# A change to a kernel

A Trainium2 kernel in Tile. Each change is traced through the code before it is run; then its result is given, and at the end why.

## The inputs

From the reference program:

~~~python
D_MODEL = 1024
BATCH = 1
SEQ = 256
DEPTH = 2
DEC_BATCH = 1
DEC_SEQ = 1024
PAST_LEN = 256
GRID_W = 64
N_EVEN = (DEPTH + 1) // 2
N_ODD = DEPTH // 2
EPS = 1e-6
ROPE_BASE = 10000.0
NEG_INF = -1e30
Q_BLOCK = 128
A_HEADS = 16
A_KV_HEADS = 4
A_HEAD_DIM = 64
A_WIDTH = A_HEADS * A_HEAD_DIM
A_KV_WIDTH = A_KV_HEADS * A_HEAD_DIM
WINDOW = 128
BLOCK = 128
B_HEADS = 4
B_HEAD_DIM = 256
B_WIDTH = B_HEADS * B_HEAD_DIM
B_CHUNK = 64
B_CONV = 3
C_HEADS = 16
C_NOPE = 64
C_ROPE = 32
C_VDIM = 64
C_Q_RANK = 384
C_KV_RANK = 256
C_WIDTH = C_HEADS * C_VDIM
AB_SIZES = [A_WIDTH, A_KV_WIDTH, A_KV_WIDTH, A_WIDTH, B_WIDTH, B_WIDTH, B_WIDTH, B_WIDTH, B_WIDTH, 4 * B_HEADS]
AB_IN = sum(AB_SIZES)
AB_SPLITS = [sum(AB_SIZES[:i + 1]) for i in range(len(AB_SIZES) - 1)]
C_SIZES = [C_Q_RANK, C_KV_RANK, C_ROPE, C_WIDTH]
C_IN = sum(C_SIZES)
C_SPLITS = [sum(C_SIZES[:i + 1]) for i in range(len(C_SIZES) - 1)]
kernel_name = "hybrid_dit_swa_mlstm_mla_step"
F32 = jnp.float32
~~~

The reference program's inputs, by name, type and shape:

~~~text
x_prompt: float32 [1, 256, 1024]
x_sample: float32 [1, 1024, 1024]
cache_a_k: float32 [1, 1, 256, 4, 64]
cache_a_v: float32 [1, 1, 256, 4, 64]
state_b_mem: float32 [1, 1, 2, 4, 256, 256]
state_b_norm: float32 [1, 1, 2, 4, 256]
state_b_max: float32 [1, 1, 2, 4]
cache_c_kv: float32 [1, 1, 256, 256]
cache_c_krope: float32 [1, 1, 256, 32]
c: float32 [1, 1024]
c_ctx: float32 [1024]
norm_g: float32 [2, 1024]
w_mod: float32 [2, 1024, 3072]
b_mod: float32 [2, 3072]
w_in_ab: float32 [1, 1024, 7696]
sink_a: float32 [1, 16]
conv_b: float32 [1, 3, 2048]
gate_bias_b: float32 [1, 16]
norm_b: float32 [1, 1024]
w_out_ab: float32 [1, 2048, 1024]
w_in_c: float32 [1, 1024, 1696]
q_norm_c: float32 [1, 384]
w_qb_c: float32 [1, 384, 1536]
kv_norm_c: float32 [1, 256]
w_kvb_c: float32 [1, 256, 2048]
w_out_c: float32 [1, 1024, 1024]
final_norm: float32 [1024]
~~~

## The kernel

This version passes the check below. Parts that the changes do not touch are left out, as marked.

~~~python
import itertools
import re
from contextlib import ExitStack
from functools import partial
import numpy as np
import concourse.bass as bass
import concourse.tile as tile
from concourse import mybir
F32 = mybir.dt.float32
F32R = mybir.dt.float32r
BF16 = mybir.dt.bfloat16
AF = mybir.ActivationFunctionType
# ... lines 13 to 22 left out
KD = D // 128
# ... lines 24 to 82 left out
class Kern:
# ... lines 84 to 105 left out
    def t(self, pool, shape, dt, tag, bufs=None):
        return pool.tile(shape, dt, tag=tag, name=self.nm(tag), **({"bufs": bufs} if bufs else {}))
    def set_psum(self, **banks):
# ... lines 109 to 112 left out
        for p in reversed(list(self.psum)):
            self.psum[p] = self.psum.pop(p)
# ... lines 115 to 124 left out
    def dma(self, out, in_):
        f = lambda a: a.bitcast(F32) if a.dtype == F32R else a
        self.nc.sync.dma_start(f(out), f(in_))
# ... lines 128 to 130 left out
    K = Kern(tc, I, O, dbg)
    with ExitStack() as ctx:
        K.const = ctx.enter_context(tc.tile_pool(name="const", bufs=1))
        K.dram = ctx.enter_context(tc.tile_pool(name="dram", bufs=1, space=DRAM))
        K.left = lambda n: tc.alloc_tile_pool(name=n, bufs=1, side="left", reuse_waits="tile")
        K.right = lambda n: tc.alloc_tile_pool(name=n, bufs=1, side="right", reuse_waits="tile")
        K.set_psum(S=6, T=2)
# ... lines 138 to 141 left out
def pipelined(gens, ahead):
    waiting = []
    for g in gens:
        for use in g:
            waiting.append(use)
            if len(waiting) > ahead:
                waiting.pop(0)()
            yield
    for use in waiting:
        use()
class Flow:
# ... lines 153 to 156 left out
    def step(self):
        for f in self.due.pop(self.now, ()):
            f()
    def drain(self):
        while self.due:
# ... lines 162 to 165 left out
    K.ident = c.tile([128, 128], F32, tag="ident", name="ident")
    K.small = c.tile([128, 5, 128], F32, tag="small", name="small")
# ... lines 168 to 170 left out
    K.vpad = unit[:, 1:5].rearrange("p (a e) -> p a e", a=2)
    K.sel = [unit[:, 1:3], unit[:, 0:2]]
    K.mhalf = c.tile([128, 1], F32, tag="mhalf", name="mhalf")
    nc.vector.memset(K.mhalf, -0.5)
class Startup:
    def __init__(self, K, sp, first, after):
        c = K.const
        self.K, self.sp, self.first, self.after = K, sp, first, after
        self.units = first.fn(first.w)
        first.w[:], after.w[:] = [None] * KD, [None] * KD
        K.condT = c.tile([128, 16], F32, tag="condT", name="condT")
        K.gcol = c.tile([128, 16], F32, tag="gcol", name="gcol")
        K.cw = c.tile([128, 3, 16], F32, tag="cw", name="cw")
        K.modd = [K.t(K.dram, [2, 3 * D], F32, f"modd{l}") for l in range(2)]
        ab = c.tile([128, 2, 2, 8], F32, tag="AB0", name="AB0")
        self.ab = ab.rearrange("p i c k -> p i k c")
        K.Bm, K.A = [ab[:, 0], None], [ab[:, 1], None]
# ... lines 188 to 193 left out
    def run(self, order, room):
        K, nc = self.K, self.K.nc
        self.G = room
        self.by = dict(a=nc.scalar, v=nc.vector, p=nc.gpsimd)
        K.flow = self
# ... lines 199 to 201 left out
        while self.kept or self.last:
            if not self.kept:
                self.kept, self.last = self.last, []
            self.kept.pop(0)()
        K.flow = None
# ... lines 207 to 218 left out
        K = self.K
        K.nc.vector.scalar_tensor_tensor(K.condT, self.th, 1.0, self.cols[:, 0:16], ALU.add, ALU.mult)
        K.condP = cond_cols(K, self.sp)
# ... lines 222 to 237 left out
    def ask(self, b, a):
        b.ask()
        self.wf[b, a] = b.wf.pop(0)
# ... lines 241 to 247 left out
        self.K.nc.scalar.activation(jk, self.x[t], AF.Square, accum_out=ss)
# ... lines 249 to 298 left out
    def C(self, q):
# ... lines 300 to 322 left out
    def t(self, ci, k, by):
        K, t, cd = self.K, self.xT[ci][:, k, :], 0 if ci < 2 else 1
        self.scaled(by, t, t, K.A[0][:, cd, k:k + 1], K.Bm[0][:, cd, k:k + 1])
# ... lines 326 to 342 left out
    def v(self, ci, j):
        u = self.units[3 * j + ci]
        u.done(u.ps)
        taken, before = self.kept.pop(), len(self.kept)
# ... lines 347 to 350 left out
def mod_steps(K, p, blocks, ahead, width=512):
# ... lines 352 to 354 left out
    def ask():
        if parts:
            l, f, k = parts.pop(0)
            w = K.t(p, [128, width], F32, "mw", ahead)
# ... lines 359 to 368 left out
    for _ in range(ahead):
        ask()
    late = None
    for l, f in blocks:
        acc = K.t(p, [128, 2, width], F32, "macc", 2)
        for k in range(KD):
            w = asked.pop(0)
# ... lines 376 to 382 left out
            if late and k == 5:
                late()
                late = None
            yield
        late = partial(total, l, f, acc)
    if late:
        late()
# ... lines 390 to 401 left out
        K.A[1], K.Bm[1] = [K.const.tile([128, 2, 8], F32, tag=f"{n}1", name=f"{n}1") for n in "AB"]
# ... lines 403 to 446 left out
class DenseBlock:
    def __init__(self, K, wp, cols, fn, bufs, width, src="w_in_ab"):
        self.K, self.wp, self.cols, self.fn, self.bufs, self.width = K, wp, cols, fn, bufs, width
# ... lines 450 to 452 left out
        K, F, a = self.K, sum(n for _, n in self.cols), 2 * self.asked
# ... lines 454 to 460 left out
    def split(self):
        K, F, wf = self.K, sum(n for _, n in self.cols), self.wf.pop(0)
# ... lines 463 to 467 left out
    def load(self):
        while len(self.w) < KD:
# ... lines 470 to 492 left out
        self.K, self.w, self.fs, self.F, self.h, self.l, self.done, self.across = K, w, fs, F, h, l, done, across
# ... lines 494 to 497 left out
        K = self.K
# ... lines 499 to 509 left out
        K = self.K
# ... lines 511 to 533 left out
        K = self.K
# ... lines 535 to 545 left out
def weave(main, n, side, total, lag=0):
    spent = 0
    for i in range(n):
        next(main, None)
        while spent * n < (i + 1 - lag) * total:
            spent += next(side, total)
    for _ in side:
        pass
class Dense:
# ... lines 555 to 559 left out
    def stream(self, n, step=0):
        for _ in range(n):
            b = self.blocks.pop(0)
# ... lines 563 to 565 left out
            for cost in b.run():
                self.t += cost if step else 0
                while step and self.t >= step:
                    next(self.mods, None)
                    self.t -= step
                yield cost
    def units(self, n):
        for _ in range(n):
            b = self.cur = self.blocks.pop(0)
# ... lines 575 to 582 left out
    def pump(self, now):
# ... lines 584 to 592 left out
        if b.wf and len(b.w) < 2 * b.bufs - KD and now >= b.when[0]:
            b.when.pop(0)
# ... lines 595 to 597 left out
def gate_row(K, p, l, cd, tag="gate"):
# ... lines 599 to 608 left out
def hT_chunk(K, l, ci, xs_tiles, tmp_pool):
# ... lines 610 to 612 left out
    A, B = K.A[l], K.Bm[l]
# ... lines 614 to 628 left out
def norm_x(K, pool, x, bufs=5):
# ... lines 630 to 644 left out
def rope(K, pool, ps, P, tok0, N, tab, rot, eng=None):
# ... lines 646 to 653 left out
def split_out(K, pool, src, P, N, scale, dh, dl, eng=None):
# ... lines 655 to 680 left out
def split_to(K, pool, src, P, N, scale, dh, dl, l=None, eng=None):
# ... lines 682 to 702 left out
def silu2_out(K, pool, ps, N, dst, tag="sz_th"):
# ... lines 704 to 708 left out
def layer_ab(K):
# ... lines 710 to 717 left out
    d["aT"] = [dram([KD, 128, 128], F32, f"aT{t}") for t in range(NT)]
# ... lines 719 to 724 left out
    K.hTh, K.hTl = [], []
    for ci, (t0, N) in enumerate(CHUNKS):
        K.hTh.append(hp.tile([128, KD, N], F32R, tag=f"hh{ci}", name=f"hTh{ci}"))
        K.hTl.append(hp.tile([128, KD, N], F32R, tag=f"hl{ci}", name=f"hTl{ci}"))
# ... lines 729 to 737 left out
    start = Startup(K, sp, blocks.pop(0), blocks[0])
# ... lines 739 to 743 left out
        K.cvp = right("conv")
    gp = tp = None
    K.set_psum(T=3, S=5)
    with K.tc.manual_schedule():
        start.run(STARTUP, room)
    K.set_psum(S=6, T=2)
# ... lines 750 to 757 left out
    K.tp = gtp = left("gtmp")
# ... lines 759 to 765 left out
    K.tp = tp
    K.y1 = [K.t(K.dram, [128, D], F32, f"y1_{t}") for t in range(NT)]
    K.y2 = [K.t(K.dram, [128, D], F32, f"y2_{t}") for t in range(NT)]
# ... lines 769 to 771 left out
    K.wat = {}
    def release():
        for pool in (stage, tp, wp):
            pool.release()
        K.ring = None
# ... lines 777 to 788 left out
        K.early = [partial(ask, 2)]
        late = [14, 15, 0, 1]
        return place_wout(K, hp, w, wt, p, late, 4, [(k, half) for half in range(2) for k in late])
    def outputs():
        return out_steps(K, at, Attention.ORDER, wt, lambda tt: gate[0 if tt < 8 else 1], lambda tt: x_src(K, tt),
                          lambda tt: ((d["bT"][tt], 0, 5), (d["bT"][tt], 5, 8, d["aT"][tt], 0, 2)), lambda tt: K.y1[tt], first)
    K.set_psum(S=3, mm=3, T=2)
    bp = left("mls")
    K.flow = Flow()
    with K.tc.manual_schedule():
        K.pairs = True
        beside_memory(K, bp, dense, 23, 230)
        K.pairs, K.spread = False, True
        bp.release()
        gp.release()
        K.set_psum(D=2, mm=3, V=1)
# ... lines 805 to 809 left out
        begin, steps = outputs()
        beside_attention(K, ap, dense, place_wout(K, hp, w, wt, stage, [8, 9, 10, 11, 12, 13], 3, bufs=2), first, steps,
                         release)
    K.flow = None
    ap.release()
    K.set_psum(S=5, T=3)
    p = left("wo2")
    wt, splits = load_wout(K, p, w, range(2, 8), early)
    for _ in steps:
        if splits:
            splits.pop(0)()
    assert not splits
    while opened:
        opened.pop().release()
    K.lat = right("hT1")
    hp = K.hp1 = right("hT2")
    K.hTh, K.hTl = [], []
    for ci, (t0, N) in enumerate(CHUNKS):
        hp = K.hp1 if ci else K.lat
        K.hTh.append(hp.tile([128, KD, N], F32R, tag=f"hh{ci}", name=f"h1Th{ci}"))
        K.hTl.append(hp.tile([128, KD, N], F32R, tag=f"hl{ci}", name=f"h1Tl{ci}"))
    wp = K.w1 = right("w1")
    sp = right("cst")
    K.cblocks = c_blocks(K)
    K.cblocks[0].load()
    xst = []
    for tt in range(NT):
        if tt in (0, 8):
            gate = gate_row(K, p, 0, tt // 8)
        y = out_tile(K, p, [(d["aT"][tt], 2, 5), (d["aT"][tt], 5, 8)], wt, gate, K.y1[tt], 3)
# ... lines 840 to 849 left out
        self.K, self.src = K, src
# ... lines 851 to 859 left out
def place_wout(K, p, src, wt, stage, ks, lag, order=None, bufs=4):
# ... lines 861 to 877 left out
def load_wout(K, p, src, ks, early):
    nc = K.nc
    K.wbufs = 2 * len(ks) + 1
# ... lines 881 to 885 left out
    def split(i):
        wf = wfs.pop(0)
# ... lines 888 to 892 left out
def out_tile(K, p, srcs, wt, gate, res, nk, each=None, xb=1, fast=False):
# ... lines 894 to 968 left out
        t0, N = CHUNKS[ci]
# ... lines 970 to 978 left out
    K.sink = ap.tile([128, 16], F32, tag="sink", name="sink")
    K.dma(K.sink, K.I["sink_a"].to_broadcast([128, 16]))
    K.mask = ap.tile([128, 768], F32, tag="mask", name="mask")
# ... lines 982 to 986 left out
        split_to(K, K.tp, ps, 128, N, None, dh, dl, l=K.sc(K.tp, [128, 512], F32R, "so_l"))
    def q_done(ci, j, ps):
        t0, N = CHUNKS[ci]
# ... lines 990 to 992 left out
        t0, N = CHUNKS[ci]
# ... lines 994 to 998 left out
class Attention:
    ORDER = (0, 1, 2, 8, 3, 4, 5, 9, 6, 7)
    LEAD = 12
    def __init__(self, K, ap):
        self.K, self.ap = K, ap
# ... lines 1004 to 1007 left out
        self.use, self.score, self.ask = {}, {}, {}
        for G in self.G:
            G.t0, G.t1 = t, t + len(G.kbs) - 1
            for i in range(len(G.kbs)):
                self.use[t + i] = G, i
# ... lines 1013 to 1041 left out
    def run(self, pump, extra):
        K, flow = self.K, self.K.flow
        for i in range(self.end + 5):
# ... lines 1045 to 1055 left out
            if i in self.use:
                G, k = self.use[i]
                G.turn(k)
                G.split(k)
            if i - 1 in self.use:
                G, k = self.use[i - 1]
# ... lines 1062 to 1070 left out
            def first():
                if i - 1 in self.use:
                    G, k = self.use[i - 1]
# ... lines 1074 to 1082 left out
class Group:
# ... lines 1084 to 1097 left out
        K, d, g, b = self.A.K, self.A.K.d, self.g, self.b
# ... lines 1099 to 1101 left out
    def load_gate(self):
        K, d, g, b = self.A.K, self.A.K.d, self.g, self.b
        self.sz = K.t(self.A.ap, [128, 2, 128], F32, "att_z", 2)
        K.dma(self.sz, d["sza"][g][:, b * 128:(b + 1) * 128].rearrange("(j p) t -> p j t", p=128))
    def scores(self, h):
        K, (kh, kl), b, off, c0 = self.A.K, self.A.kk, self.b, self.off, self.c0
# ... lines 1108 to 1115 left out
        K, ap, S = self.A.K, self.A.ap, self.D[h]
# ... lines 1117 to 1133 left out
        self.A.K.nc.scalar.activation(pv, pv, AF.Exp, bias=nm[:, i], scale=-1.0, accum_out=den[:, i])
# ... lines 1135 to 1142 left out
        K, o = self.A.K, k * 128
# ... lines 1144 to 1147 left out
        K, ap = self.A.K, self.A.ap
# ... lines 1149 to 1153 left out
        K, kb = self.A.K, self.kbs[k]
# ... lines 1155 to 1159 left out
    def out(self):
        K, nc, sz = self.A.K, self.A.K.nc, self.sz
# ... lines 1162 to 1167 left out
        def gated():
            nc.gpsimd.tensor_mul(o, o, sz)
            K.later(lambda: K.dma(K.d["aT"][self.b][2 * self.g:2 * self.g + 2].rearrange("j p t -> p j t"), o))
        K.later(gated)
def beside_attention(K, ap, dense, place, first, steps, release):
    A = Attention(K, ap)
# ... lines 1174 to 1178 left out
    def extra(i):
        nonlocal spent, left, place
        before = spent, left
        while spent < 20 and spent < max(3, (i + 1) * 10 / lead if i < lead else 10 + (i + 1 - lead) / 4):
            spent += next(units, 20)
# ... lines 1184 to 1187 left out
        if i in asks:
            next(place)
# ... lines 1190 to 1193 left out
        while i in begun or i > n + 8 and left > 10 + 145 * (A.end - i) / (A.end - n - 8):
            next(steps)
# ... lines 1196 to 1201 left out
def out_steps(K, at, tts, wt, gate, res, srcs, dst, first, nk=5):
# ... lines 1203 to 1263 left out
    K.nb = pp.tile([128, 8], F32, tag="nb", name="nb")
    nc.vector.tensor_scalar(K.nb, nb[:, 0:8], 0.5, None, ALU.mult)
    K.n0 = pp.tile([128, 2, 4, 2, 2], F32, tag="n0", name="n0")
    K.n1 = pp.tile([128, 2, 4, 2], F32, tag="n1", name="n1")
# ... lines 1268 to 1373 left out
    K.w0 = pp.tile([128, 2, 4, NT], F32, tag="w0b", name="w0b")
# ... lines 1375 to 1379 left out
    K.cols = []
# ... lines 1381 to 1413 left out
        t0, N = CHUNKS[ci]
# ... lines 1415 to 1458 left out
class Visit:
# ... lines 1460 to 1465 left out
    def __init__(self, K, bp, h, st, kept, c, dr, sample, first, last, other, turn=False):
        self.K, self.bp, self.h, self.st, self.kept = K, bp, h, st, kept
# ... lines 1468 to 1474 left out
        K, d, h, c, dr = self.K, self.K.d, self.h, self.c, self.dr
# ... lines 1476 to 1498 left out
    def load_state(self):
        K, I, h, dr = self.K, self.K.I, self.h, self.dr
        if self.first and self.sample:
            C = self.st[self.key] = K.t(self.bp, [128, 2, 258], F32, "Cs", 2)
            K.dma(C[:, :, 0:256], I["state_b_mem"][0, 0, dr, h].rearrange("(j p) e -> p j e", p=128))
            K.nc.vector.tensor_copy(C[:, :, 256:258], K.n0[:, dr, h])
# ... lines 1505 to 1512 left out
    def load_silu(self):
        if not self.other:
            self.sz = self.K.t(self.bp, [128, 256], F32, "sz", 3)
            self.K.dma(self.sz, self.part(768))
    def masked(self):
        K, nc = self.K, self.K.nc
# ... lines 1519 to 1523 left out
        K, nc = self.K, self.K.nc
# ... lines 1525 to 1540 left out
        K, nc, c, um = self.K, self.K.nc, self.c, self.um
# ... lines 1542 to 1554 left out
    def state_split(self):
        if not self.zero:
            K, C = self.K, self.st[self.key]
            self.Ch, self.Cl = [K.t(self.bp, [128, 2, 258], F32R, n, 2) for n in ("Ch", "Cl")]
            K.nc.scalar.copy(self.Ch, C)
            K.nc.vector.tensor_sub(self.Cl, C, self.Ch.bitcast(F32))
    def split(self):
        K, nc = self.K, self.K.nc
# ... lines 1563 to 1575 left out
        K = self.K
# ... lines 1577 to 1595 left out
    def update(self):
        K, nc, c = self.K, self.K.nc, self.c
        if self.renew:
            if self.zero:
                self.st[self.key] = K.t(self.bp, [128, 2, 258], F32, "Cp", 2)
            C = self.st[self.key]
            for j, o in enumerate(self.dC):
                if self.zero:
                    nc.vector.tensor_copy(C[:, j, :], o)
                else:
                    nc.vector.scalar_tensor_tensor(C[:, j, :], C[:, j, :], K.w0[:, self.dr, self.h, c:c + 1], o,
                                                   ALU.mult, ALU.add)
    def normal(self):
        K, nc, out = self.K, self.K.nc, self.H
# ... lines 1610 to 1638 left out
    def gated(self):
        if not self.other:
            K = self.K
            for j in range(2):
                s = slice(j * 128, (j + 1) * 128)
                K.nc.vector.scalar_tensor_tensor(self.hh[:, s], self.pt[:, s], K.nb[:, 2 * self.h + j:2 * self.h + j + 1],
                                                 self.sz[:, s], ALU.mult, ALU.mult)
# ... lines 1646 to 1654 left out
    def keep_state(self):
        if self.final:
            K, C, dr, h = self.K, self.st[self.key], self.dr, self.h
            K.dma(K.O["new_state_b_mem"][0, 0, dr, h].rearrange("(j p) e -> p j e", p=128), C[:, :, 0:256])
            K.nc.vector.tensor_copy(K.n1[:, dr, h], C[:, :, 256])
# ... lines 1660 to 1676 left out
def beside_memory(K, bp, dense, n, total):
# ... lines 1678 to 1682 left out
    for s in range(slots):
# ... lines 1684 to 1689 left out
        while spent * slots < (s + 1) * total:
            spent += next(units, total)
# ... lines 1692 to 1699 left out
def c_blocks(K):
    d = K.dc = {}
# ... lines 1702 to 1704 left out
    d["sz"] = [dram([128, T], F32, f"csz{j}") for j in range(8)]
    d["aT"] = [dram([KD, 128, 256], F32, f"caT{c}") for c in range(5)]
    def z_block(z, wt):
        def done(ci, j, ps):
            t0, N = CHUNKS[ci]
            silu2_out(K, K.szp, ps, N, d["sz"][2 * z + j][:, t0:t0 + N])
# ... lines 1711 to 1716 left out
def latent(K, b, tt, ps):
# ... lines 1718 to 1733 left out
    for f in K.behind.pop((b, tt), ()):
        f()
def q_latent(K, ci):
    t0, N = CHUNKS[ci]
# ... lines 1738 to 1743 left out
    t0, N = CHUNKS[ci] if ci < 3 else (0, 256)
# ... lines 1745 to 1751 left out
def q_rope(K, wr, q, ci):
    t0, N = CHUNKS[ci]
    ps = K.ps()
    products(K, ps[:, 0:N], [t[:, :, q * 128:(q + 1) * 128] for t in wr], [t[ci] for t in K.cq], 3)
    rope_out(K, ps, 128, t0, N, ci < 2, *[K.dc["qr"][s][q][:, t0:t0 + N] for s in range(2)], low=K.nc.gpsimd if ci and q > 1 else None)
# ... lines 1757 to 1771 left out
def k_rope(K, ci):
# ... lines 1773 to 1777 left out
    rope_out(K, pt, 32, t0, N, ci < 2, *[K.dc["kr"][s][:, o:o + N] for s in range(2)], **({} if ci == 1 else dict(add=K.nc.gpsimd, low=K.nc.gpsimd)))
# ... lines 1779 to 1786 left out
def layer_c(K):
    nc, I, d = K.nc, K.I, K.dc
# ... lines 1789 to 1801 left out
    K.cc = cu.tile([128, 2, 288], F32, tag="cc", name="cc")
    dense = Dense(K.cblocks)
    K.dma(K.rtab, I["k_ropec"].rearrange("p (a t) -> p a t", a=2))
    K.dma(K.cc[:, :, 0:256], I["cache_c_kv"][0, 0].rearrange("(a p) f -> p a f", p=128))
    K.dma(K.cc[:, :, 256:288], I["cache_c_krope"][0, 0].rearrange("(a p) f -> p a f", p=128))
    dense.run(1)
    ncol = K.ncol = cu.tile([128, 5], F32, tag="ncol", name="ncol")
    ps = K.psT()
    K.tr(ps[:, 0:5], qnr)
    nc.vector.tensor_scalar(ncol[:, 0:3], ps[:, 0:3], QSC, None, ALU.mult)
    nc.vector.tensor_copy(ncol[:, 3:5], ps[:, 3:5])
    dense.mods = mod_steps(K, cm, [(1, 2 * D + f) for f in range(0, D, 256)], 4, 256)
    dense.run(3, 0.8)
    for _ in dense.mods:
        pass
    cm.release()
    K.szp.release()
    p = K.cu2 = left("cu2")
    wr = [p.tile([128, 3, 512], F32R, tag=f"wr{s}", name=f"wr{s}") for s in range(2)]
    for k in range(3):
        w = K.t(p, [128, 512], F32, "rp_t", 2)
        K.dma(w.rearrange("p (h c) -> p h c", h=16),
              I["w_qb_c"][0, k * 128:(k + 1) * 128].rearrange("p (h c) -> p h c", c=96)[:, :, 64:96])
        nc.scalar.copy(wr[0][:, k], w)
        nc.gpsimd.tensor_sub(wr[1][:, k], w, wr[0][:, k].bitcast(F32))
    K.cu3 = None
    k_rope(K, 3)
    pre = [K.t(p, [128, 2, 2, 2, 64], F32, "wk", 3) for _ in range(3)]
    for w, o in zip(pre, (0, 0, 256)):
        K.dma(w, I["w_kvb_c"][0, :, o:o + 256].rearrange("(k p) (h a c) -> p k h a c", p=128, h=2, a=2))
    K.u = {}
    ckv = [[], []]
    def keys_latent(ci):
        if not ci:
            for t, nm in zip(ckv, ("hh0", "hl0")):
                whole = K.t(K.lat, [128, KD, 512], F32R, nm)
                t += [whole[:, k:k + 2, :] for k in range(0, KD, 2)]
        kv_latent(K, ci, ckv)
    K.behind = {(0, 5): [partial(q_latent, K, 0)], (0, 9): [partial(q_latent, K, 1)], (1, 1): [partial(q_latent, K, 2)]}
    for n, at in enumerate(((0, 7), (0, 8), (1, 0), (1, 2), (1, 3), (1, 4), (1, 6), (1, 8))):
        K.behind.setdefault(at, []).append(partial(q_rope, K, wr, n % 4, n // 4))
    for f, ci, at in ((k_rope, 0, (1, 5)), (k_rope, 1, (1, 9))):
        K.behind.setdefault(at, []).append(partial(f, K, ci))
    for ci, tt in ((0, 5), (3, 7), (1, 9)):
        K.behind.setdefault((1, tt), []).append(partial(keys_latent, ci))
    dense.run(2)
    K.w1.release()
    K.hp1.release()
    lp = K.lat
    spare = [t.pop().rearrange("p k (i g a d) -> p (k i) g a d", i=2, g=2, a=2) for t in ckv]
    wp = right("cw")
    sets = [right("ckv0"), right("cvr")]
    C = Mla(K, wp, cq, ckv)
    C.weights(0, pre[0])
    C.weights_v(0, pre[1:])
    K.cu3 = left("cu3")
    k_rope(K, 2)
    kv_latent(K, 2, ckv)
    for q in range(4):
        q_rope(K, wr, q, 2)
    C.add_set(sets[0])
    K.cu3.release()
    p.release()
    cu.release()
    ap = C.ap = left("catt")
    C.add_queries(ap)
    C.add_values(ap, sets[1], spare=spare)
    for c in range(3):
        C.keys(0, c)
    for c in range(3):
        if c == 2:
            C.queries(0, 0)
        for i in range(2):
            C.values(0, c, i)
    C.add_set(ap)
    K.set_psum(S=3, T=3, V=1, mm=1)
    for p in range(7):
        C.pair(p, C.fill(p))
    fin = {}
    def weights_out():
# ... lines 1882 to 1888 stand in the diff
                while late:
                    late.pop(0)()
                for pool in (sets[1], sets[0], wp, lp):
                    pool.release()
# ... lines 1893 to 1899 stand in the diff
                K.dma(wf, I["w_out_c"][0, k * 128:(k + 1) * 128, sl])
                if k >= 3 and not half:
                    places.append([K.t(p, [128, D], F32R, "w", K.wbufs) for _ in range(2)])
                def split(wf=wf, hl=[t[:, sl] for t in places[k]]):
                    nc.scalar.copy(hl[0], wf)
                    nc.gpsimd.tensor_sub(hl[1], wf, hl[0].bitcast(F32))
                late.append(split)
            yield
        K.dma(fin["fn"], I["final_norm"].unsqueeze(0).to_broadcast([128, D]))
    steps = weights_out()
    def out(tt):
        p = fin["p"]
        if tt in (0, 8):
            fin["gate"] = gate_row(K, p, 1, tt // 8)
        src = d["aT"][tt // 2][:, :, (tt % 2) * 128:(tt % 2) * 128 + 128]
        dst = K.O["y_sample"][0, tt * 128:(tt + 1) * 128] if tt < 8 else K.O["y_prompt"][0, (tt - 8) * 128:(tt - 7) * 128]
        ss = K.t(p, [128, 4], F32, "fss", 3)
        if not tt:
            K.t(p, [128, 40], F32, "fpad", 1)
        yf = K.t(p, [128, 512], F32, "fyf", 1) if tt == NT - 1 else None
        def square(sl, y, x):
            nc.scalar.activation(x[:, sl], y[:, sl], AF.Square, accum_out=ss[:, sl.start // 256:sl.start // 256 + 1])
            if tt == NT - 1 and sl.start:
                nc.gpsimd.tensor_mul(yf[:, sl.start - 512:sl.stop - 512], y[:, sl], fin["fn"][:, sl])
        y = out_tile(K, p, [(src, 0, 4), (src, 4, 8)], fin["w"], fin["gate"], K.y2[tt], 4, square, fast=tt == NT - 1)
        if not tt:
            K.t(p, [128, 40], F32, "gpad", 1)
        if tt == NT - 1:
            nc.vector.tensor_scalar(ss[:, 2:3], ss[:, 2:3], ss[:, 0:1], D * EPS, ALU.add, ALU.add)
            nc.vector.tensor_scalar(ss[:, 3:4], ss[:, 3:4], ss[:, 2:3], 1.0 / D, ALU.add, ALU.mult)
            r = K.t(p, [128, 1], F32, "fr", 4)
            nc.gpsimd.tensor_tensor(r, ss[:, 3:4], K.mhalf, ALU.pow)
            nc.vector.scalar_tensor_tensor(y[:, 0:512], y[:, 0:512], r[:, 0:1], fin["fn"][:, 0:512], ALU.mult, ALU.mult)
            nc.scalar.mul(yf, yf, r[:, 0:1])
            K.dma(dst[:, 0:512], y[:, 0:512])
            K.dma(dst[:, 512:1024], yf)
            return
        nc.vector.tensor_add(ss[:, 0:1], ss[:, 0:1], ss[:, 2:3])
        r = rstd_of(K, p, ss[:, 0:1], D, EPS, "fr")
        for n in range(0, D, 512):
# ... lines 1940 to 1946 stand in the diff
    for tt in range(4, NT):
        out(tt)
    fin["p"].release()
    ap.release()
    lq.release()
class Mla:
    SLOTS = ((3, 4, 5), (0, 1, 2), (3, 5, 0), (4, 6, 1), (0, 2, 4), (3, 5, 1), (4, 6, 3), (0, 2, 1))
    def __init__(self, K, wp, cq, ckv):
# ... lines 1955 to 1961 stand in the diff
                for par in range(2)]
        for s in range(2):
            K.dma(keys[0][s][64:96, :], kr[s])
            for o in (0, 32):
                K.dma(keys[1][s][o:o + 32, :], kr[s])
        self.KV.append(keys)
    def add_values(self, *pools, spare):
        n = 0
        tiles = []
        for pool, k in zip(pools, (3, 2)):
            tiles += [pool.tile([128, 4, 2, 2, 64], F32R, tag=f"cV{i}", name=f"cV{i}") for i in range(n, n + k)]
            n += k
        tiles[3:3] = spare
        self.V = {(p, c): tiles[i] for p, row in enumerate(self.SLOTS) for c, i in enumerate(row)}
    def add_queries(self, pool):
        K = self.K
        for c, (_, N) in enumerate(CHUNKS):
            t = [[pool.tile([128, N], F32R, tag=f"cQ{c}{par}{s}", name=f"cQ{c}{par}{s}") for s in range(2)]
                 for par in range(2)]
            for s in range(2):
                K.nc.gpsimd.tensor_scalar(t[1][s][0:32, :], K.small.rearrange("p a f -> p (a f)")[0:32, 0:N], 0.0, 1.0, ALU.mult, ALU.mult)
            self.Q.append(t)
    def weights(self, p, wk=None):
        K, wp, nc = self.K, self.wp, self.K.nc
        wq = K.t(wp, [128, 3, 2, 96], F32, "wq", 1)
        K.dma(wq, K.I["w_qb_c"][0, :, p * 192:(p + 1) * 192].rearrange("(k p) (h c) -> p k h c", p=128, h=2))
        if wk is None:
            wk = K.t(wp, [128, 2, 2, 2, 64], F32, "wk", 1)
            K.dma(wk, K.I["w_kvb_c"][0, :, p * 256:(p + 1) * 256].rearrange("(k p) (h a c) -> p k h a c", p=128, h=2, a=2))
        q = [K.t(wp, [128, 3, 2, 64], F32R, f"wq{s}", 1) for s in "hl"]
        nc.scalar.copy(q[0], wq[:, :, :, 0:64])
        nc.gpsimd.tensor_sub(q[1], wq[:, :, :, 0:64], q[0].bitcast(F32))
        kk = [K.t(wp, [128, 2, 2, 64], F32R, f"wk{s}", 1) for s in "hl"]
        nc.scalar.copy(kk[0], wk[:, :, :, 0])
        nc.gpsimd.tensor_sub(kk[1], wk[:, :, :, 0], kk[0].bitcast(F32))
        self.w[p] = [[t.rearrange("p k h c -> p k (h c)") for t in w] for w in (q, kk)]
    def weights_v(self, q, wks=None):
        K, wp, nc = self.K, self.wp, self.K.nc
        vv = [K.t(wp, [128, 2, 4, 64], F32R, f"wv{s}", 1) for s in "hl"]
        for i in range(2):
            if wks:
                wk = wks[i]
            else:
                wk = K.t(wp, [128, 2, 2, 2, 64], F32, "wk", 1)
                o = q * 512 + i * 256
                K.dma(wk, K.I["w_kvb_c"][0, :, o:o + 256].rearrange("(k p) (h a c) -> p k h a c", p=128, h=2, a=2))
            h, l = [t[:, :, 2 * i:2 * i + 2] for t in vv]
            nc.scalar.copy(h, wk[:, :, :, 1])
            nc.gpsimd.tensor_sub(l, wk[:, :, :, 1], h.bitcast(F32))
        self.wv[q] = [t.rearrange("p k h c -> p k (h c)") for t in vv]
    def spread(self, ps, dst, cols):
        for par in range(2):
            r = slice(par * 64, par * 64 + 64)
            split_sb(self.K, ps[r], *[t[r, cols] for t in dst[par]])
    def keys(self, p, c):
        ps = self.K.ps()
        products(self.K, ps, self.w[p][1], [t[c] for t in self.ckv], 2)
        self.spread(ps, self.KV[p % 2], slice(c * 512, (c + 1) * 512))
    def values(self, q, c, i):
        K = self.K
        ps = K.ps()
        for j in range(2):
            s = slice((2 * i + j) * 128, (2 * i + j + 1) * 128)
            products(self.K, ps[:, j * 256:(j + 1) * 256], [t[c][:, :, s] for t in self.ckv], self.wv[q], 2)
        src = ps.rearrange("p (j g h d) -> p j g h d", j=2, g=2, h=2)
        for g in range(2):
            v = self.V[2 * q + g, c][:, 2 * i:2 * i + 2]
            split_sb(K, src[:, :, g], v[:, :, :, 0, :], v[:, :, :, 1, :])
    def queries(self, p, ci):
        K, (t0, N) = self.K, CHUNKS[ci]
        ps = K.ps()
        products(self.K, ps[:, 0:N], self.w[p][0], [t[ci] for t in self.cq], 3)
        self.spread(ps[:, 0:N], self.Q[ci], slice(0, N))
        for par, r in ((0, 64), (1, 32)):
            h = (2 * p + par) % 4 * 32
            for s in range(2):
                K.dma(self.Q[ci][par][s][r:r + 32, :], K.dc["qr"][s][p // 2][h:h + 32, t0:t0 + N])
    def fill(self, p):
        q = (p + 1) // 2
        o = 0 if p else 8
        f = [(o, partial(self.queries, p, 1)), (o + (2 if p else 6), partial(self.queries, p, 2)), (4, partial(self.weights, p + 1))]
        if p % 2:
            f += [(8, partial(self.weights_v, q))]
            f += [(14 + 4 * i, partial(self.values, q, i // 2, i % 2)) for i in range(4)]
        elif p:
            f += [(7 + i, partial(self.values, q, 2, i)) for i in range(2)]
        f += [(12 + 6 * c, partial(self.keys, p + 1, c)) for c in range(3)]
        return sorted(f + [(33, partial(self.queries, p + 1, 0))], key=lambda x: x[0])
    def pair(self, p, fill):
        n = 0
        for _ in self.scores(p):
            self.ahead += 1
            if self.ahead > 6 and self.use_step():
                next(self.use)
            while fill and fill[0][0] <= n:
                fill.pop(0)[1]()
            n += 1
    def finish(self):
# ... lines 2060 to 2068 stand in the diff
        K, nc, ap, keys = self.K, self.K.nc, self.ap, self.KV[p % 2]
        for t0, par in ((t0, par) for t0 in range(0, T, 256) for par in range(2)):
            sample = t0 < TS
            ci = t0 // 512
            rows = slice(0, 128 if par else 96)
            Q, KK = [t[rows] for t in self.Q[ci][par]], [t[rows] for t in keys[par]]
            P = {}
            mx = K.t(ap, [128, 2, 3], F32, "cmx", 3)
            den = K.t(ap, [128, 2, 3], F32, "cden", 3)
            def part(bank, bo, b, k0, n):
                q0 = t0 - CHUNKS[ci][0] + b * 128
                qs = slice(q0, q0 + 128)
                o = bank[:, bo:bo + n]
                K.mm(o, Q[0][:, qs], KK[0][:, k0:k0 + n], True, False)
                K.mm(o, Q[0][:, qs], KK[1][:, k0:k0 + n], False, False)
                K.mm(o, Q[1][:, qs], KK[0][:, k0:k0 + n], False, True)
                return o
            def finish(b):
                st = K.t(ap, [128, 8], F32, "cst", 4)
                nm, wt, dw, rd = st[:, 0:1], st[:, 1:4], st[:, 4:7], st[:, 7:8]
                if sample:
                    nc.vector.tensor_reduce(nm, mx[:, b, :], AX.X, ALU.min)
                    nc.scalar.activation(wt, mx[:, b, :], AF.Exp, bias=nm, scale=-1.0)
                    nc.gpsimd.tensor_mul(dw, den[:, b, :], wt)
                    nc.vector.reduce_sum(rd, dw, axis=AX.X)
                    nc.vector.reciprocal(rd, rd)
                    for c in range(3):
                        pv = P[b, c]
                        nc.gpsimd.tensor_scalar(pv, pv, wt[:, c:c + 1], rd, ALU.mult, ALU.mult)
                else:
                    nc.vector.reciprocal(rd, den[:, b, 0:1])
                    nc.gpsimd.tensor_scalar(P[b, 0], P[b, 0], rd, 1.0, ALU.mult, ALU.mult)
            def both(k0, c):
                S = K.psS()
                t = K.t(ap, [128, 512], F32, "cPc", 4)
                for b in range(2):
                    part(S, b * 256, b, k0, 256)
                nc.vector.tensor_reduce(mx[:, :, c], S.rearrange("p (b k) -> p b k", b=2), AX.X, ALU.max, negate=True)
                for b in range(2):
                    P[b, c] = t[:, b * 256:(b + 1) * 256]
                    nc.scalar.activation(P[b, c], S[:, b * 256:(b + 1) * 256], AF.Exp,
                                         bias=mx[:, b, c:c + 1], accum_out=den[:, b, c:c + 1])
            def one(b, c):
                S = K.psS()
                part(S, 0, b, c * 512, 512)
                nc.vector.tensor_reduce(mx[:, b, c:c + 1], S, AX.X, ALU.max, negate=True)
                P[b, c] = K.t(ap, [128, 512], F32, "cP" + "ab"[c], 4)
                nc.scalar.activation(P[b, c], S, AF.Exp, bias=mx[:, b, c:c + 1],
                                     accum_out=den[:, b, c:c + 1])
            if sample:
                one(0, 0)
                yield
                one(0, 1)
                yield
                both(1024, 2)
                finish(0)
                yield
                one(1, 0)
                yield
                one(1, 1)
                finish(1)
            else:
                both(1280, 0)
                finish(0)
                finish(1)
            self.queue.append((p, par, t0, P))
            yield
    def uses(self):
        K, nc = self.K, self.K.nc
        pending = None
        o = sz = None
        while True:
            if not self.queue:
                yield "empty"
                continue
            p, par, t0, P = self.queue.pop(0)
# ... lines 2145 to 2151 stand in the diff
            for i in range(0, nk, 2):
                T_ = K.psT()
                for k in range(2):
                    for b in range(2):
                        s = slice((i + k) % 4 * 128, ((i + k) % 4 + 1) * 128)
                        K.tr(T_[:, k * 256 + b * 128:k * 256 + (b + 1) * 128], P[b, i // 4][:, s])
                ph = K.t(ap, [128, 512], F32R, "cph", 3)
                pl = K.t(ap, [128, 512], F32R, "cpl", 3)
                nc.scalar.copy(ph, T_)
                nc.vector.tensor_sub(pl, T_, ph.bitcast(F32))
                yield "T"
                if pending:
                    pending()
                def pending(i=i, ph=ph, pl=pl, av=av, p=p, par=par, t0=t0, kb0=kb0, nk=nk, o=o, sz=sz):
                    for k in range(2):
                        sl = slice(k * 256, (k + 1) * 256)
                        v = self.V[p, (kb0 + i) // 4][:, (kb0 + i + k) % 4, par].rearrange("p a d -> p (a d)")
                        K.mm(av[:, 0:256], v, ph[:, sl], i + k == 0, False)
                        K.mm(av[:, 0:256], v, pl[:, sl], False, i + k == nk - 1)
                    if i + 2 < nk:
                        return
                    r, oth = slice(par * 64, par * 64 + 64), slice(64 - par * 64, 128 - par * 64)
                    nc.scalar.mul(o[r], av[oth, 0:256], 0.5)
# ... lines 2175 to 2181 stand in the diff
        "cache_c_krope", "c", "c_ctx", "norm_g", "w_mod", "b_mod", "w_in_ab", "sink_a", "conv_b", "gate_bias_b",
        "norm_b", "w_out_ab", "w_in_c", "q_norm_c", "w_qb_c", "kv_norm_c", "w_kvb_c", "w_out_c", "final_norm"]
_OUTS = [("y_prompt", (1, 256, 1024)), ("y_sample", (1, 1024, 1024)), ("new_cache_a_k", (1, 1, 256, 4, 64)),
         ("new_cache_a_v", (1, 1, 256, 4, 64)), ("new_state_b_mem", (1, 1, 2, 4, 256, 256)),
         ("new_state_b_norm", (1, 1, 2, 4, 256)), ("new_state_b_max", (1, 1, 2, 4)),
         ("new_cache_c_kv", (1, 1, 256, 256)), ("new_cache_c_krope", (1, 1, 256, 32))]
def _layouts(inputs):
    inputs = {n: np.asarray(a) for n, a in inputs.items()}
    cols = [inputs["c"], inputs["c_ctx"], inputs["norm_g"], inputs["b_mod"][0, 0:2 * D], inputs["conv_b"][0],
            inputs["b_mod"][1, 0:2 * D], inputs["norm_b"], inputs["state_b_norm"][0, 0]]
    w = inputs["w_mod"][0, :, 0:2 * D].reshape(KD, 128, 2 * KD, 128)
    return {"k_cols": np.ascontiguousarray(np.concatenate([a.reshape(-1, 128) for a in cols]).T),
            "k_wmod": np.ascontiguousarray(w.transpose(2, 1, 0, 3)).reshape(2 * KD, 128, D)}
def kernel(**inputs):
    import concourse.bacc as _bacc
    from concourse.bass_utils import run_bass_kernel_spmd as _run
    nc = _bacc.Bacc("TRN2", target_bir_lowering=False, num_devices=1)
    arrays, I, O = {}, {}, {}
    feeds = {n: np.ascontiguousarray(inputs[n]) for n in _INS}
    feeds.update(_constants())
    feeds.update(_layouts(inputs))
    for n, a in feeds.items():
        arrays[f"in_{n}"] = a
        I[n] = nc.dram_tensor(f"in_{n}", a.shape, mybir.dt.from_np(a.dtype), kind="ExternalInput").ap()
    for n, shape in _OUTS:
        O[n] = nc.dram_tensor(f"out_{n}", shape, F32, kind="ExternalOutput").ap()
    with tile.TileContext(nc, schedule_with_timeline_sim=True) as tc:
        body(tc, I, O)
    r = _run(nc, [arrays], core_ids=[0])
    return tuple(r.results[0][f"out_{n}"] for n, _ in _OUTS)
~~~

## The check

Each version is built for the chip and then run in the instruction-level simulator with its race detector on. The run must end, and the outputs must be finite and agree with the reference within bounds. A version can fail by a data race, a semaphore race, a deadlock, NaN or inf, wrong values, a read of memory that it has not written, or a refusal by the build. The simulator fills memory that was never written with NaN and refuses most reads of bytes that still belong to an earlier tile. Tile gives a tile its slot at its first write; tiles of one tag take their slots in the order in which the code first writes them, while other ready work may be reordered; a deadlock over slots is found when the kernel is built.

## Change 1, to the kernel above

~~~diff
--- before.py
+++ after.py
@@ -1882,7 +1882,7 @@
         more = [K.t(lq, [128, 3, D], F32R, "cq", 2) for _ in range(2)]
         places, late = [[t[:, k, :] for t in more] for k in range(3)], []
         fin["w"] = places
-        for i in range(2 * KD + 1):
+        for i in range(2 * KD + 3):
             k, half = divmod(i, 2)
             sl = slice(half * 512, half * 512 + 512)
             if i == 6:
@@ -1893,7 +1893,7 @@
                 p = fin["p"] = right("fin")
                 fin["fn"] = p.tile([128, D], F32, tag="fn", name="fn")
                 K.wbufs = 12
-            while len(late) > (0 if i < 6 else KD if i < 12 else 2 * KD - i):
+            while len(late) > (0 if i < 6 else KD - 1 if i < 2 * KD else 3 * (2 * KD + 2 - i)):
                 late.pop(0)()
             if i < 2 * KD:
                 wf = K.t(wp, [128, 512], F32, "wqwk"[2 * half:2 * half + 2], 1) if k < 3 else K.t(p, [128, 512], F32, "w", 12)
@@ -1940,7 +1940,7 @@
             sl = slice(n, n + 512)
             nc.vector.scalar_tensor_tensor(y[:, sl], y[:, sl], r[:, 0:1], fin["fn"][:, sl], ALU.mult, ALU.mult)
             K.dma(dst[:, sl], y[:, sl])
-    C.pair(7, [(0, partial(C.queries, 7, 1)), (2, partial(C.queries, 7, 2)), *[(4 + i, partial(next, steps, None)) for i in range(18)],
+    C.pair(7, [(0, partial(C.queries, 7, 1)), (2, partial(C.queries, 7, 2)), *[(4 + i, partial(next, steps, None)) for i in range(20)],
                (24, partial(out, 0)), (29, partial(out, 1)), (34, partial(out, 2)), (39, partial(out, 3))])
     C.finish()
     K.ps = K.psS
@@ -1955,7 +1955,7 @@
         self.K, self.wp, self.cq, self.ckv = K, wp, cq, ckv
         self.w, self.KV, self.Q, self.queue = {}, [], [], []
         self.wv = {}
-        self.use, self.ahead, self.tail = self.uses(), 0, None
+        self.use, self.ahead, self.tail, self.late = self.uses(), 0, None, None
     def add_set(self, pool):
         K, kr, n = self.K, self.K.dc["kr"], len(self.KV)
         keys = [[pool.tile([128, 1536], F32R, tag=f"cK{n}{par}{s}", name=f"cK{n}{par}{s}") for s in range(2)]
@@ -2060,9 +2060,16 @@
         while self.use_step():
             next(self.use)
         self.tail()
+        if self.late:
+            self.late.pop()()
     def use_step(self):
         if next(self.use) == "empty":
             return False
+        if self.late:
+            self.late[0] -= 1
+            if not self.late[0]:
+                self.late.pop()()
+                self.late = None
         self.ahead -= 1
         return True
     def scores(self, p):
@@ -2145,7 +2152,7 @@
             ap = self.ap
             if not par:
                 o = K.t(ap, [128, 256], F32, "co", 1)
-                sz = K.t(ap, [128, 256], F32, "csz", 2)
+                sz = K.t(ap, [128, 256], F32, "csz", 3)
                 K.dma(sz, K.dc["sz"][p][:, t0:t0 + 256])
             kb0, nk = (0, 10) if t0 < TS else (10, 2)
             av = K.psV()
@@ -2175,7 +2182,7 @@
                     nc.vector.scalar_tensor_tensor(o[r], av[r, 0:256], 0.5, o[r], ALU.mult, ALU.add)
                     if par:
                         nc.gpsimd.tensor_mul(sz, o, sz)
-                        K.dma(K.dc["aT"][t0 // 256][p], sz)
+                        self.late = [2, partial(K.dma, K.dc["aT"][t0 // 256][p], sz)]
                 self.tail = pending
                 yield "V"
 _INS = ["x_prompt", "x_sample", "cache_a_k", "cache_a_v", "state_b_mem", "state_b_norm", "state_b_max", "cache_c_kv",
~~~

### Trace

1. The hunks, in diff order.
 - `weights_out`: the loop grows from 17 to 19 trips, and the limit on `late` becomes 0, then 7 for trips 6 to 15, then `3 * (18 - i)`. Tag "w" in pool "fin" (12 slots) is affected.
 - `C.pair(7, ...)`: 20 `next(steps)` entries at n = 4..23 instead of 18.
 - `Mla.__init__`: new field `self.late`.
 - `finish`: after `self.tail()`, a leftover `self.late` is popped and called.
 - `use_step`: counts `self.late[0]` down and issues the held call at zero.
 - `uses`: tag "csz" goes from 2 to 3 slots (1 KiB more per partition).
 - `pending`: the DMA of `sz` to `K.dc["aT"][t0 // 256][p]` is stored in `self.late` with count 2 instead of being issued.

2. Do the 12 "w" slots suffice for the new lag? Trip 6 empties `late` at `while late: late.pop(0)()`. Trips 6 to 13 write eight `wf` tiles and hold eight splits.
 Trip 14 finds 8 > 7 and runs split 6. It first writes the two k=3 weight tiles (10 live) and its reads free wf6 (9); then wf14 makes 10. Trip 15 runs split 7 (9 live), and wf15 makes 10.
 Trip 16, limit 6: split 8 adds two (12 live) and frees one; split 9 frees one (10). Trip 17, limit 3: splits 10, 11, 12 peak at 12 and leave 11. Trip 18, limit 0: split 13 leaves 10, split 14 reaches 12, split 15 ends at 10.
 The peak is exactly 12. wf6..wf13 take 0..7, k=3 takes 8 and 9, wf14 and wf15 take 10 and 11, and k=4 takes 0 and 1, whose readers ran in splits 6 and 7. The last pair, k=7 in split 14, takes 6 and 7, whose readers were splits 12 and 13. No cycle forms.

3. Are all weights and `fn` traced before `out(0)`? The generator yields 19 times, and the 20th `next` runs the `final_norm` DMA and returns the default None. Entries run at n = 4..23, and `out(0)` stands at 24. The list stays sorted, so `fill[0][0] <= n` meets each one on time. For i = 16..18, k is 8 or 9, but `if i < 2 * KD` guards every use of `places[k]`. The pool release stays at trip 6, n = 10. Closed.

4. Is three enough for "csz"? A steady sample item (`nk` = 10) takes five steps, a prompt item (`nk` = 2) one. Around a pair boundary the tiles for t0=768, t0=1024 and the next pair's t0=0 can all be live, because the new `sz` is loaded inside the `next` that precedes the countdown. That is three tiles in three slots, and the t0=768 store then follows without waiting on a fourth. The growth is 1 KiB; the pool total cannot be formed because the contents of `const` and `lq` are left out.

5. When does the held DMA come out? `pair` and `finish` both call `use_step()`, whose `next` runs to `yield "T"`, then `next(self.use)`, which runs the previous `pending()` and reaches `yield "V"`.
 So `self.late` is set in the V half of step s. Step s+1 makes the count 1, and step s+2 makes it 0 and calls the DMA.
 In pair 7 steps trail score yields by six. Item (t0=0, par 0) is steps 1 to 5, par 1 is 6 to 10; its last `pending` runs in step 11 and its DMA is issued in step 13, yield 19, n = 18. `out(0)` at n = 24 comes later. For t0=256 the DMA is step 23, n = 28, and `out(2)` is at n = 34. These reads of `d["aT"][tt // 2]` are traced after their writes.

6. Can a second assignment replace a held DMA? Middle trip, end of a pair p < 7: the last `pending` of (p, par 1, 768) runs in the V half of the step for (p, par 0, 1024), setting `[2, ...]`. The step for (p, par 1, 1024) makes it 1, and its V half runs the par 0 `pending`, which stores nothing because of `if par:`. The next step's T half, from pair p+1, makes it 0 and issues the DMA; only then does the V half run the par 1 prompt `pending` and assign anew. Nothing is lost there.

7. The last trip, pair 7. Sample items use steps 1 to 40, and the two prompt items are steps 41 and 42.
 - Step 41, V half: `pending` of (7, 1, 768) sets `self.late = [2, DMA to aT[3][7]]`.
 - Step 42, T half: the count becomes 1. V half: the par 0 prompt `pending`, no store; `self.tail` becomes the `pending` of (7, 1, 1024).
 - Next `use_step`: the queue is empty, so `if next(self.use) == "empty": return False` leaves before the countdown.
 - `self.tail()` runs the par 1 prompt `pending`: `i + 2 < nk` is 2 < 2, false, so it reaches `self.late = [2, partial(K.dma, K.dc["aT"][t0 // 256][p], sz)]` with t0 = 1024. The list that held the `aT[3][7]` DMA is replaced.
 - `if self.late: self.late.pop()()` issues only the `aT[4][7]` DMA.
 Could another line write `aT[3][7]`? The only printed store to `K.dc["aT"]` is the one in `pending`, once per (p, t0). None remains for p = 7, t0 = 768.

8. Who reads those bytes? `for tt in range(4, NT): out(tt)` follows `C.finish()`. For tt = 6 and 7, `src = d["aT"][tt // 2]` is `aT[3]`, and `(src, 4, 8)` covers plane 7. `aT` is a DRAM scratch array with one entry per 256 tokens, `[KD, 128, 256]`; planes 0 to 6 of entry 3 are stored by pairs 0 to 6, plane 7 never. That plane holds the simulator's NaN fill, and `out_tile` would read it for sample rows 768 to 1023.

9. Weighing. The lost store follows from host-side Python order, so it holds on every schedule. The "w" slots fit exactly, and the "csz" space, the one item not summed, grows by 1 KiB. The forecast is a failure when `out(6)` reads plane 7 of `aT[3]`, memory never written; NaN is the symptom that follows from that read.

Verdict before the run: it reads memory that it has not written, or goes out of bounds (chance of passing: 3 in 100).

### Result

The version produced NaN or inf.

~~~text
NonfiniteError: caT3_4130_19318 has 16384 nan elements, 25%
~~~

## Trying a fix

Step 7 found this. `caT3` is `K.dc["aT"][3]`. The `(src, 4, 8)` read covers 4 × 128 × 128 = 65536 elements; 16384, or 25%, is its plane 7. A repair can issue the held DMA before `self.tail()` replaces it; only `finish` stops counting.

~~~diff
--- before.py
+++ after.py
@@ -2060,4 +2060,6 @@
         while self.use_step():
             next(self.use)
+        if self.late:
+            self.late.pop()()
         self.tail()
         if self.late:
~~~

The store to plane 7 of `aT[3]` is now issued before the last `pending` assigns `self.late` anew, so `out(6)` and `out(7)` read written bytes. The last `pending` always has `par` 1, so no emptied list is popped again. No tile or slot is added, and the first version already got through the build. What remains is a fault later in `out(6)` to `out(9)` that the NaN hid, which is unlikely. Chance of passing: 93 in 100.

The patched version passed the check.

The run confirms that issuing the held DMA ahead of `self.tail()` removes the NaN, though the patched version was not run on a chip. It cures the fault: the missing store now exists. At the end of pair 7 it gives up the last step of that one DMA's delay; the rest of the change stays. `pending`, just before it assigns `self.late`, is another place to mend. The match to `(src, 4, 8)` rests on the left-out body of `out_tile`.

## Why change 1 failed

The deciding rule comes from the code: `self.late` holds one pending call, so a new assignment is safe only after the held one was issued. Before the change `pending` called `K.dma` at once, and nothing could be replaced.

A chip would be harmed too: the store is absent from the program, so sample rows 768 to 1023 would use whatever that DRAM held (not run).

The trace in hindsight. Step 7 decided it, by running the last three trips of `use_step` and `finish` by hand; step 8 found the reader.

Step 2 found that the "w" slots fit exactly, and step 4 left the pool total open. The patched version keeps the same "w" and "csz" tags and passed, so the build accepts them. Step 8 rested on the left-out body of `out_tile` for the read; the share in the message agrees with a four-plane read. The trace named no second fault, and the run of the patched version showed none.

To carry over. When a change defers a store into a single held slot with a countdown, run the drain at the end by hand: check that no assignment replaces a call still held, above all where the loop returns before the countdown.
